# A change to a kernel

A Trainium2 kernel in raw Bass. Each change is traced through the code before it is run; then its result is given, and at the end why.

## The inputs

From the reference program:

~~~python
D_MODEL = 2048
BATCH = 1
SEQ = 512
DEPTH = 1
D_HEAD = 64
N_ATTN_HEADS = D_MODEL // 256
D_VALUE = 2 * D_HEAD
ATTN_WIDTH = N_ATTN_HEADS * D_VALUE
CONV_WIDTH = D_MODEL // 2
CONV_SIZE = 3
Q_BLOCK = 128
ROPE_THETA = 10000.0
NORM_EPS = 1e-5
DEEPNORM_ALPHA = (2.0 * DEPTH) ** 0.25
DEEPNORM_BETA = (8.0 * DEPTH) ** -0.25
SEG_WIDTHS = (ATTN_WIDTH, ATTN_WIDTH, ATTN_WIDTH, ATTN_WIDTH,
              CONV_WIDTH, CONV_WIDTH, CONV_WIDTH, CONV_WIDTH,
              D_MODEL, D_MODEL)
IN_WIDTH = sum(SEG_WIDTHS)
SEG_SPLITS = tuple(int(v) for v in np.cumsum(SEG_WIDTHS)[:-1])
kernel_name = "hybrid_diffattn_shortconv_gated_deepnorm"
_drawn_inputs = setup_inputs
def setup_inputs(seed: int = 0) -> dict:
    key = jax.random.key(seed)
    ks = jax.random.split(key, 20)
    f32 = jnp.float32
    L, D = DEPTH, D_MODEL
    nrm = lambda k, shape: jax.random.normal(k, shape, f32)
    x = nrm(ks[0], (BATCH, SEQ, D))
    c = nrm(ks[1], (BATCH, D))
    positions = jnp.broadcast_to(jnp.arange(SEQ, dtype=jnp.int32), (BATCH, SEQ))
    w_mod = nrm(ks[2], (L, D, 3 * D)) * (0.2 * D ** -0.5)
    b_mod = nrm(ks[3], (L, 3 * D)) * 0.02
    col_scale = jnp.concatenate([
        jnp.full((w,), DEEPNORM_BETA if i in (2, 6) else 1.0, f32)
        for i, w in enumerate(SEG_WIDTHS)])
    w_in = nrm(ks[4], (L, D, IN_WIDTH)) * (D ** -0.5) * col_scale
    lq1 = nrm(ks[5], (L, D_HEAD)) * 0.1
    lk1 = nrm(ks[6], (L, D_HEAD)) * 0.1
    lq2 = nrm(ks[7], (L, D_HEAD)) * 0.1
    lk2 = nrm(ks[8], (L, D_HEAD)) * 0.1
    subln_gain = 1.0 + 0.02 * nrm(ks[9], (L, D_VALUE))
    conv_w = nrm(ks[10], (L, CONV_SIZE, CONV_WIDTH)) * (CONV_SIZE ** -0.5)
    w_proj_a = nrm(ks[11], (L, ATTN_WIDTH, D)) * (DEEPNORM_BETA * ATTN_WIDTH ** -0.5)
    w_proj_b = nrm(ks[12], (L, CONV_WIDTH, D)) * (DEEPNORM_BETA * CONV_WIDTH ** -0.5)
    w_out = nrm(ks[13], (L, D, D)) * (DEEPNORM_BETA * D ** -0.5)
    ln_gain = 1.0 + 0.02 * nrm(ks[14], (L, D))
    ln_bias = 0.02 * nrm(ks[15], (L, D))
    return {"x": x, "c": c, "positions": positions, "w_mod": w_mod, "b_mod": b_mod,
            "w_in": w_in, "lambda_q1": lq1, "lambda_k1": lk1, "lambda_q2": lq2,
            "lambda_k2": lk2, "subln_gain": subln_gain, "conv_w": conv_w,
            "w_proj_a": w_proj_a, "w_proj_b": w_proj_b, "w_out": w_out,
            "ln_gain": ln_gain, "ln_bias": ln_bias}
def setup_inputs(seed=0):
    import zlib
    import numpy as np
    out = dict(_drawn_inputs(seed))
    spreads = {}
    factors = {'b_mod': 8.0,
     'lambda_q1': 200.0,
     'lambda_k1': 8.0,
     'lambda_q2': 8.0,
     'lambda_k2': 8.0,
     'subln_gain': 111.29,
     'conv_w': 4.026,
     'w_proj_a': 3.367,
     'w_proj_b': 4.109,
     'ln_gain': 21.425,
     'ln_bias': 21.331}
    for name, (base, spread) in spreads.items():
        noise = np.random.default_rng([zlib.crc32(name.encode()), seed]).standard_normal(out[name].shape)
        drawn = base * np.exp(spread * noise) if base else spread * noise
        out[name] = __import__('jax').numpy.asarray(drawn.astype(out[name].dtype))
    for name, factor in factors.items():
        out[name] = (out[name] * factor).astype(out[name].dtype)
    return out
~~~

## The kernel

This version passes the check below. Parts that the changes do not touch are left out, as marked.

~~~python
from contextlib import ExitStack
import itertools
import numpy as np
import concourse.bass as bass
from concourse import mybir
F32 = mybir.dt.float32
F32R = mybir.dt.float32r
I32 = mybir.dt.int32
ALU = mybir.AluOpType
ACT = mybir.ActivationFunctionType
AX = mybir.AxisListType
P = 128
D = 2048
T = 512
KT = D // P
HEADS = 8
DH = 64
SEG = 1024
NT = T // P
COLS = 512
GATE_A, GATE_B = 8 * SEG, 8 * SEG + D
EPS = 1e-5
ALPHA = 2.0 ** 0.25
LAMBDA_INIT = 0.8 - 0.6
BIG = 3.0e38
RAW_START = 4
BASE = 1
GROUPS = 8
G_COLS = 2 * P
MOD_CHUNKS = 4
MOD_STEPS = 4
SCALE_SLOTS = 8
SHIFT_SLOTS = 4
SHIFTS = D // COLS
SCALE_STEPS = GROUPS * MOD_CHUNKS * MOD_STEPS
Y_PARTS = (((0, 1024), (1024, 2048)),) * (NT - 1) + (((0, 1024), (1024, 1664), (1664, 2048)),)
Y_COUNT = tuple(itertools.accumulate(len(parts) for parts in Y_PARTS))
SHARED = 2
LEAD = 3
SLOTS = 4
HC_HALVES, HC_BLOCKS = 16, 2
MERGE_HALVES, MERGE_BLOCKS = 12, 2
OUT_HALVES, OUT_BLOCKS = 8, 1
MERGES = D // COLS
G2 = GROUPS * 2 + 2
Q0 = G2 + 8
HEAD0 = Q0 + 8
FIRST_BLOCKS = 2
G_TILES = 3
SPILLED = 12
ENDS = SPILLED // 4
A0, A_BLOCK0 = HEAD0 + HEADS * HC_HALVES - HC_HALVES // 2, FIRST_BLOCKS + HEADS * HC_BLOCKS
A_END0 = A0 + MERGE_HALVES
A_END_BLOCK = A_BLOCK0 + MERGE_BLOCKS
B0, B_BLOCK0 = A_END0 + 4 * ENDS, A_END_BLOCK + ENDS
BIAS_PIECES = 6
SHIFT_BEFORE = (G2 + 1, G2 + 4, G2 + 7, Q0 + 3)
O0, O_BLOCK0 = B0 + MERGES * MERGE_HALVES, B_BLOCK0 + MERGES * MERGE_BLOCKS
HALVES = O0 + (D // COLS) * OUT_HALVES
PHASE_TILES = ((3, 2), (1, 0))
SCORE_AT = {(0, 3): (0, 0), (0, 2): (1, 0), (1, 3): (2, 0), (1, 2): (3, 0),
            (0, 1): (0, 0), (0, 0): (0, 256), (1, 1): (1, 0), (1, 0): (1, 256)}
TURNED_AT = {3: (0, 0), 2: (1, 0), 0: (1, 384), 1: (2, 0)}
PROB_AT = {3: 0, 2: 512, 0: 896, 1: 1024}
PACKED = 1280
C_IDENT, C_MASK, C_FREQ, C_SIGN, C_WIDTH = 0, 128, 256, 257, 258
def constants():
    c = np.zeros((P, C_WIDTH), np.float32)
    c[:, C_IDENT:C_IDENT + P] = np.eye(P)
    q, k = np.meshgrid(np.arange(P), np.arange(P), indexing="ij")
    c[:, C_MASK:C_MASK + P] = np.where(k <= q, BIG, -BIG)
    freq = (10000.0 ** (-np.arange(0, DH, 2) / DH)).astype(np.float32)
    c[:, C_FREQ] = np.tile(freq, 4)
    c[:, C_SIGN] = np.where((np.arange(P) // 32) % 2 == 0, -1.0, 1.0)
    return c
def decoder_block(nc, x, xT, cT, positions, w_mod, b_mod, b_cols, w_in, lams, gain, conv_w, w_tail,
                  ln_gain, ln_bias, consts, out):
    ctx = ExitStack()
    with ctx:
        def sb(name, shape, dt=F32, scope=None):
            return (scope or ctx).enter_context(nc.sbuf_tensor(name, shape, dt))
        def sem(name):
            return ctx.enter_context(nc.semaphore(name))
        cst = sb("cst", [P, C_WIDTH])
        c_col = sb("c_col", [P, KT])
        b_col = sb("b_col", [P, 2 * KT])
# ... lines 87 to 101 left out
        raw = sb("raw", [P, 2, 4, COLS])
# ... lines 103 to 109 left out
        def stage(name_shapes):
            scope = ExitStack()
            made = [sb(n, s, d, scope) for n, s, d in name_shapes]
            scope.close()
            return made
# ... lines 115 to 145 left out
        acc = ctx.enter_context(nc.psum_tensor("acc", [P, 4, COLS], F32))
        sc = ctx.enter_context(nc.psum_tensor("sc", [P, 3, 512], F32))
        misc = ctx.enter_context(nc.psum_tensor("misc", [P, 512], F32))
        g_raw = nc.dram_tensor("g_raw", (SPILLED * P, T), F32, kind="Internal").ap().rearrange(
            "(n p) t -> p n t", p=P)
        def scale_in(c):
            at = (c % SCALE_SLOTS) * MOD_STEPS * G_COLS
            return w_mod_in[:, at:at + MOD_STEPS * G_COLS].rearrange("p (k c) -> p k c", k=MOD_STEPS)
        def shift_in(d):
            at = (d % SHIFT_SLOTS) * MOD_STEPS * COLS
            return w_mod_in[:, at:at + MOD_STEPS * COLS].rearrange("p (k c) -> p k c", k=MOD_STEPS)
        def scores(m, t, first, last):
            b, c0 = SCORE_AT[m, t]
            return misc[:, c0 + first:c0 + last] if b == 3 else sc[:, b, c0 + first:c0 + last]
        ident = cst[:, C_IDENT:C_IDENT + P]
        mask = cst[:, C_MASK:C_MASK + P]
        b_in = sem("b_in")
        small_in = sem("small_in")
        ones_set = sem("ones_set")
        c_in = sem("c_in")
        first_x = sem("first_x")
        first_raw = sem("first_raw")
        first_hi = sem("first_hi")
        first_lo = sem("first_lo")
        first_sums = sem("first_sums")
        b_ready = sem("b_ready")
        sums_ready = sem("sums_ready")
        x_landed = [sem(f"x_landed{g}") for g in range(GROUPS)]
        bias_in = sem("bias_in")
        sums_clear = sem("sums_clear")
        scale_landed = [sem(f"scale_landed{s}") for s in range(SCALE_SLOTS)]
        shift_landed = [sem(f"shift_landed{s}") for s in range(SHIFT_SLOTS)]
        mod_step = sem("mod_step")
        shift_ready = sem("shift_ready")
        u2_full = sem("u2_full")
        u2_lo_ready = sem("u2_lo_ready")
        sc_drained = sem("sc_drained")
        g_stored = [sem(f"g_stored{n}") for n in range(4)]
# ... lines 184 to 190 left out
        mod_ready = sem("mod_ready")
# ... lines 192 to 196 left out
        raw_landed = [sem("raw_landed0"), sem("raw_landed1")]
        hi_ready = sem("hi_ready")
        lo_ready = sem("lo_ready")
        half_done = sem("half_done")
# ... lines 201 to 228 left out
        step = sem("step")
# ... lines 230 to 233 left out
        SMALL = 5
        block = ctx.enter_context(nc.Block())
        @block.gpsimd
        def _(pool):
            def store(n, first, tiles, source):
                pool.dma_start(g_raw[:, first:first + tiles, :], source).then_inc(g_stored[n], 16)
            for n in range(4):
                pool.wait_ge(bank_drained[n], 1 + BASE)
# ... lines 242 to 249 left out
            def gate_piece(i, m):
                pool.wait_ge(gate_free, i * 4 + (m + 1))
                pool.dma_start(gate_in[:, :],
                               w_mod[bass.ds(i * (2 * P) + (m // 2) * P, P),
                                     2 * D + (m % 2) * (D // 2):2 * D + (m % 2 + 1) * (D // 2)]
                               ).then_inc(gate_landed, 16)
            def bias_piece(i, j):
                pool.wait_ge(bias_free, i * BIAS_PIECES + (j + 3))
                pool.dma_start(bias_w[:, :],
                               w_in[bass.ds(i * (2 * P) + (j // 3) * P, P),
                                    GATE_A + (j % 3) * COLS:GATE_A + (j % 3 + 1) * COLS]
                               ).then_inc(bias_landed, 16)
            pool.wait_ge(u2_lo_ready, KT)
            with pool.Fori(0, HEADS) as i:
                for m in range(4):
# ... lines 265 to 274 left out
        def _(sp):
            def wait_raw(i, per, u):
                sp.wait_ge(lo_ready, i * (2 * per) + (2 * (u - 1) + RAW_START))
            def head_unit(s, col, raw_slot):
                rows = w_in[s * 4 * P:(s + 1) * 4 * P, 0:4 * SEG]
                quarter(rows, col, raw_slot)
            def conv_unit(s, col, raw_slot):
                rows = w_in[s * 4 * P:(s + 1) * 4 * P, 4 * SEG:8 * SEG]
                quarter(rows, col, raw_slot)
            def quarter(rows, col, raw_slot, tiles=4):
                view = rows.rearrange("(k p) (g c) -> p k g c", p=P, g=4)
                for k in range(tiles):
                    sp.dma_start(raw[:, raw_slot, k, :].rearrange("p (g c) -> p g c", g=4),
                                 view[:, k, :, bass.ds(col, P)]).then_inc(raw_landed[raw_slot], 16)
            def first_tile(k):
                sp.dma_start(x_in[:, k, :], xT[k * P:(k + 1) * P, :]).then_inc(x_landed[0] if k else first_x, 16)
                row = w_in[k * P:(k + 1) * P, GATE_A:GATE_A + (4 + G_TILES) * P]
                landed, each = (raw_landed[0], 32) if k else (first_raw, 16)
                sp.dma_start(raw[:, 0, k, :], row[:, 0:COLS]).then_inc(landed, each)
                sp.dma_start(raw[:, 0, 2 + k, 0:G_TILES * P], row[:, COLS:COLS + G_TILES * P]).then_inc(landed, each)
            def scale_chunk(c):
                g, n = divmod(c, MOD_CHUNKS)
                if c >= SCALE_SLOTS:
                    sp.wait_ge(mod_step, MOD_STEPS * (c - SCALE_SLOTS + 1))
                if SCALE_SLOTS <= c < SCALE_SLOTS + MOD_CHUNKS:
                    sp.wait_ge(first_sums, c - SCALE_SLOTS + 1)
                rows = w_mod[n * MOD_STEPS * P:(n + 1) * MOD_STEPS * P, D + g * G_COLS:D + (g + 1) * G_COLS]
                sp.dma_start(scale_in(c), rows.rearrange("(k p) c -> p k c", p=P)
                             ).then_inc(scale_landed[c % SCALE_SLOTS], 16)
            def shift_chunk(d):
                j, n = divmod(d, MOD_CHUNKS)
                if d < SHIFT_SLOTS:
                    sp.wait_ge(mod_step, SCALE_STEPS - MOD_STEPS * (SCALE_SLOTS - 2 * d - 2))
                else:
                    sp.wait_ge(mod_step, SCALE_STEPS + MOD_STEPS * (d - SHIFT_SLOTS + 1))
                rows = w_mod[n * MOD_STEPS * P:(n + 1) * MOD_STEPS * P, j * COLS:(j + 1) * COLS]
                sp.dma_start(shift_in(d), rows.rearrange("(k p) c -> p k c", p=P)
                             ).then_inc(shift_landed[d % SHIFT_SLOTS], 16)
            def plain_unit(w, r, col, i, per, unit):
                wait_raw(i, per, unit)
                sp.dma_start(raw[:, unit % 2], w[r * 4 * P:(r + 1) * 4 * P, bass.ds(col, COLS)].rearrange(
                    "(k p) c -> p k c", p=P)).then_inc(raw_landed[unit % 2], 64)
            def x_pair(g):
                sp.dma_start(x_in[:, 2 * g:2 * g + 2, :],
                             xT[g * 2 * P:(g + 1) * 2 * P, :].rearrange("(k p) t -> p k t", p=P)
                             ).then_inc(x_landed[g], 16)
            def pair_unit(g):
                if g >= 2:
                    wait_raw(0, 0, g)
                rows = w_in[g * 2 * P:(g + 1) * 2 * P, GATE_A:GATE_A + (4 + G_TILES) * P].rearrange(
                    "(k p) c -> p k c", p=P)
                sp.dma_start(raw[:, g % 2, 0:2, :], rows[:, :, 0:COLS]).then_inc(raw_landed[g % 2], 32)
                sp.dma_start(raw[:, g % 2, 2:4, 0:G_TILES * P], rows[:, :, COLS:COLS + G_TILES * P]
                             ).then_inc(raw_landed[g % 2], 32)
            for n in range(MOD_CHUNKS):
                scale_chunk(n)
            first_tile(0)
            first_tile(1)
            for n in range(MOD_CHUNKS):
                scale_chunk(MOD_CHUNKS + n)
            x_pair(1)
            pair_unit(1)
            for g in range(2, GROUPS):
                scale_chunk(g * MOD_CHUNKS)
                scale_chunk(g * MOD_CHUNKS + 1)
                x_pair(g)
                scale_chunk(g * MOD_CHUNKS + 2)
                pair_unit(g)
                scale_chunk(g * MOD_CHUNKS + 3)
            wait_raw(0, 0, GROUPS)
            sp.dma_start(raw[:, 0, :, :].rearrange("p a (b c) -> p (a b) c", c=P),
                         w_in[:, GATE_A + (4 + G_TILES) * P:GATE_A + (5 + G_TILES) * P].rearrange(
                             "(k p) c -> p k c", p=P)).then_inc(raw_landed[0], 64)
            def gate_unit(r):
                plain_unit(w_in, r, GATE_A + 2 * COLS, 0, 0, G2 // 2 + r)
            def first_unit(r):
                wait_raw(0, 0, Q0 // 2 + r)
                head_unit(r, 0, (Q0 // 2 + r) % 2)
# ... lines 353 to 356 left out
            shift_chunk(3)
            sp.dma_start(cst[:, :], consts).then_inc(small_in, 16)
            sp.dma_start(sin[:, :].bitcast(I32), positions.broadcast_to([P, T])).then_inc(small_in, 16)
            sp.dma_start(conv_col[:, :], conv_w).then_inc(small_in, 16)
            sp.dma_start(gain_col[:, :], gain).then_inc(small_in, 16)
            sp.dma_start(lam_in[:, :, :].rearrange("p a d -> p (a d)"),
                         lams.broadcast_to([P, 4 * DH])).then_inc(small_in, 16)
# ... lines 364 to 408 left out
            for t in range(NT):
                for n, (c0, c1) in enumerate(Y_PARTS[t]):
                    sp.wait_ge(y_ready, Y_COUNT[t] - len(Y_PARTS[t]) + n + 1)
                    sp.dma_start(out[t * P:(t + 1) * P, c0:c1], res[:, t, c0:c1]).then_inc(stored, 16)
            sp.wait_ge(stored, 16 * Y_COUNT[-1])
        @block.scalar
        def _(act):
            def copy(dst, src):
                return act.activation(dst, src, ACT.Copy)
            def round_raw(f, i, per):
                unit = f // 2
                act.wait_ge(raw_landed[unit % 2], i * (16 * per) + 64 * (unit // 2 + 1))
                width = G_TILES * P if f < 2 * GROUPS and f % 2 else COLS
                copy(w_hi[:, f % SLOTS, :, 0:width],
                     raw[:, unit % 2, 2 * (f % 2):2 * (f % 2) + 2, 0:width]).then_inc(hi_ready, 1)
            def round_at(first, i, per, s):
                act.wait_ge(half_done, i * per + (first + s - LEAD + BASE))
                round_raw(first + s, i, per)
            def drain_head(i, z_done):
# ... lines 428 to 435 left out
                copy(v_f[:, :], acc[:, 2, :]).then_inc(bank_drained[2], 1)
                act.wait_ge(half_done, z_done)
                copy(z_a[:, :], acc[:, 3, :])
                act.activation(e_a[:, :], acc[:, 3, :], ACT.Exp, scale=-1.0
                               ).then_inc(bank_drained[3], 1)
                for n, (plain, turned) in enumerate(((q_raw, q_rot), (k_raw, k_rot))):
# ... lines 442 to 445 left out
                    ins.then_inc(qk_swapped, 1)
            act.dma_start(c_col[:, :], cT).then_inc(c_in, 16)
            act.dma_start(b_col[:, :], b_cols).then_inc(b_in, 16)
            act.sem_inc(rms_ready, BASE)
            act.wait_ge(ones_set, 1)
            act.wait_ge(b_in, 16)
            act.activation(b_col[:, KT:2 * KT], b_col[:, KT:2 * KT], ACT.Identity, bias=one_col[:, 0:1]
                           ).then_inc(b_ready, 1)
            def scaled_hi(k):
                act.activation(act_hi[:, k, :], x_in[:, k, :], ACT.Identity,
                               scale=mod[:, KT + k:KT + k + 1]).then_inc(u_ready, 1)
            for k in range(2):
                act.wait_ge(mod_ready, k + 1)
                act.wait_ge(x_landed[0] if k else first_x, 16)
                scaled_hi(k)
                for f in range(2):
                    width = G_TILES * P if f else COLS
                    if k:
                        act.wait_ge(raw_landed[0], 64)
                    else:
                        act.wait_ge(first_raw, 32)
                    copy(w_hi[:, f, k, 0:width], raw[:, 0, 2 * f + k, 0:width]).then_inc(hi_ready if k else first_hi, 1)
            round_raw(2, 0, 0)
            round_raw(3, 0, 0)
            for g in range(1, GROUPS):
                act.wait_ge(mod_ready, g + 2)
                act.wait_ge(x_landed[g], 16)
                for k in (2 * g, 2 * g + 1):
                    scaled_hi(k)
                for f in (2 * g + 2, 2 * g + 3):
                    round_at(f, 0, 0, 0)
            def drain_gates(block, last):
                dst = gate[:, :].rearrange("p (n t) -> p n t", n=4) if block == 0 else g_out
                if block:
                    act.wait_ge(g_stored[1], 16)
                    act.wait_ge(g_stored[2], 16)
                for n in range(4):
                    if n < 3:
                        act.wait_ge(bank_full[n], block + 1)
                    else:
                        act.wait_ge(half_done, last + 1 + BASE)
                    copy(dst[:, n, :], acc[:, n, :]).then_inc(bank_drained[n], 1)
            def add_shift(p):
                act.wait_ge(shift_ready, p // 2 + 1)
                act.wait_ge(half_done, G2 + p + 1 + BASE)
                for k in (2 * p, 2 * p + 1):
                    for dst in (act_hi, x_in):
                        ins = act.activation(dst[:, k, :], x_in[:, k, :], ACT.Identity,
                                             scale=mod[:, KT + k:KT + k + 1], bias=mod[:, k:k + 1])
                    ins.then_inc(u2_full, 1)
            round_at(G2, 0, 0, 0)
            drain_gates(0, 2 * GROUPS - 2)
            round_at(G2, 0, 0, 1)
            act.wait_ge(half_done, 2 * GROUPS + BASE)
            for n in range(G_TILES):
                ins = copy(g_out[:, n, :], sc[:, n, :])
            ins.then_inc(sc_drained, 1)
            round_at(G2, 0, 0, 2)
            round_at(G2, 0, 0, 3)
            act.wait_ge(half_done, G2 + BASE)
            copy(g_out[:, G_TILES, :], misc[:, :]).then_inc(o_drained, 1)
            round_at(G2, 0, 0, 4)
            add_shift(0)
# ... lines 509 to 589 left out
            for s in range(MERGE_HALVES):
                round_at(A0, 0, 0, s + LEAD)
                if s == 7:
                    for n in range(4):
                        if n < 3:
                            act.wait_ge(bank_full[n], A_BLOCK0 + 1)
                        else:
                            act.wait_ge(half_done, A0 + 8 + BASE)
                        act.wait_ge(y_split, HEADS)
                        act.activation(h[:, SPILLED + n, :], acc[:, n, :], ACT.Sigmoid
# ... lines 600 to 609 left out
            def merge_b(i, last=False):
                for s in range(MERGE_HALVES):
                    round_at(B0, i, MERGE_HALVES, s + LEAD)
                    if s == 7:
                        act.wait_ge(y_split, 2 * HEADS)
                        for n in range(4):
# ... lines 616 to 618 left out
                            else:
                                act.wait_ge(half_done, i * MERGE_HALVES + (B0 + 8 + BASE))
                            act.activation(sig_b[:, n, :], acc[:, n, :], ACT.Sigmoid
                                           ).then_inc(bank_drained[n], 1)
                    if last and s > 7:
                        act.wait_ge(half_done, O0 - 4 + BASE)
                        for k in range(3 * (s - 8), 3 * (s - 8) + 3):
                            copy(act_hi[:, k, :], h[:, k, :]).then_inc(h_hi_ready, 1)
# ... lines 627 to 629 left out
            for k in range(KT - 4, KT):
                act.wait_ge(h_ready, k + 1 + BASE)
                copy(act_hi[:, k, :], h[:, k, :]).then_inc(h_hi_ready, 1)
            act.wait_ge(half_done, O0 + BASE)
            act.wait_ge(h_split, KT)
            act.dma_start(res[:, :, :], x.rearrange("(t p) d -> p t d", p=P)).then_inc(late_in, 16)
            act.dma_start(ln_g[:, :], ln_gain.broadcast_to([P, D])).then_inc(late_in, 16)
# ... lines 637 to 643 left out
            for n in range(2):
                f = O0 + last * OUT_HALVES + SHARED + SLOTS + n
                act.wait_ge(raw_landed[(f // 2) % 2], 64 * (f // 4 + 1))
                copy(w_end_hi[:, n], raw[:, (f // 2) % 2, 2 * n:2 * n + 2, :]).then_inc(hi_ready, 1)
            for t in range(NT):
                act.wait_ge(var_ready, t + 1)
# ... lines 650 to 652 left out
        def _(dve):
            count = [0, 0]
            def own(ins):
                ins.then_inc(step, 1)
                count[1] += 1
            def settle(i=0, per=0):
                dve.wait_ge(step, i * per + (count[0] + count[1]))
            def close(per, times=1):
                assert per == count[1], (per, count)
                count[0] += per * times
                count[1] = 0
            def lo_half(first, i, per, s):
                dve.wait_ge(hi_ready, i * per + (first + s + 1))
                f = first + s
                width = G_TILES * P if f < 2 * GROUPS and f % 2 else COLS
                ins = dve.tensor_tensor(w_lo[:, f % SLOTS, :, 0:width],
                                        raw[:, (f // 2) % 2, 2 * (f % 2):2 * (f % 2) + 2, 0:width],
                                        w_hi[:, f % SLOTS, :, 0:width].bitcast(F32), ALU.subtract)
                ins.then_inc(lo_ready, 1)
            for events in (qk_ready, ya_done, yb_done, p_ready, h_ready, *bank_drained):
                dve.sem_inc(events, BASE)
            dve.sem_inc(lo_ready, RAW_START)
            dve.sem_inc(gate_free, 1)
            dve.sem_inc(bias_free, 3)
            own(dve.memset(eps_col[:, :], EPS))
            dve.memset(one_col[:, :], 1.0).then_inc(ones_set, 1)
            dve.wait_ge(c_in, 16)
            def sum_chunk(q, n, rows, width, sums):
                for a in range(MOD_STEPS):
                    e = MOD_STEPS * (MOD_CHUNKS * q + n) + a
                    dst = mod_sum[:, q % 2, a % sums, 0:width]
                    scale = c_col[:, MOD_STEPS * n + a:MOD_STEPS * n + a + 1]
                    if n == 0 and a < sums:
                        if q >= 2:
                            dve.wait_ge(mod_reduced, q - 1)
                        dve.tensor_scalar(dst, rows[:, a, :], scale, None, ALU.mult).then_inc(mod_step, 1)
                    else:
                        dve.wait_ge(mod_step, e + 1 - sums)
                        dve.scalar_tensor_tensor(dst, rows[:, a, :], scale, dst, ALU.mult, ALU.add
                                                 ).then_inc(mod_step, 1)
            def first_sums_of_tile_1(n):
                dve.wait_ge(scale_landed[n], 16)
                sum_chunk(0, n, scale_in(n)[:, :, P:2 * P], P, 2)
            def scale_sums(g, n):
                c = MOD_CHUNKS * g + n
                dve.wait_ge(scale_landed[c % SCALE_SLOTS], 16 * (c // SCALE_SLOTS + 1))
                sum_chunk(g, n, scale_in(c), G_COLS, 2)
                if n == MOD_CHUNKS - 1:
                    dve.wait_ge(mod_step, MOD_STEPS * MOD_CHUNKS * (g + 1))
                    both = mod_sum[:, g % 2, 0, 0:G_COLS], mod_sum[:, g % 2, 1, 0:G_COLS]
                    dve.tensor_tensor(both[0], both[0], both[1], ALU.add).then_inc(sums_ready, 1)
            def shift_sums(d):
                j, n = divmod(d, MOD_CHUNKS)
                dve.wait_ge(shift_landed[d % SHIFT_SLOTS], 16 * (d // SHIFT_SLOTS + 1))
                sum_chunk(GROUPS + j, n, shift_in(d), COLS, 1)
                if n == MOD_CHUNKS - 1:
                    dve.wait_ge(mod_step, MOD_STEPS * MOD_CHUNKS * (GROUPS + j + 1))
                    dve.sem_inc(sums_ready, 1)
            def scale_columns(cols, sums):
                dve.wait_ge(b_ready, 1)
                dve.tensor_tensor(mod[:, KT + cols.start:KT + cols.stop], sums,
                                  b_col[:, KT + cols.start:KT + cols.stop], ALU.add).then_inc(mod_ready, 1)
            def pair_columns(g):
                dve.wait_ge(mod_reduced, g + 1)
                scale_columns(slice(2 * g, 2 * g + 2), misc[:, 2 * g:2 * g + 2])
            def shift_columns(j):
                dve.wait_ge(b_in, 16)
                dve.wait_ge(mod_reduced, GROUPS + j + 1)
                four = slice(4 * j, 4 * j + 4)
                ins = dve.tensor_tensor(mod[:, four], sc[:, 0, four], b_col[:, four], ALU.add)
                ins.then_inc(shift_ready, 1)
            def tile_lo(k):
                dve.wait_ge(u_ready, k + 1)
                dve.scalar_tensor_tensor(act_lo[:, k, :], x_in[:, k, :], mod[:, KT + k:KT + k + 1],
                                         act_hi[:, k, :].bitcast(F32), ALU.mult, ALU.subtract
                                         ).then_inc(u_lo_ready, 1)
            def scaled_lo(g):
                dve.wait_ge(x_landed[g], 16)
                dve.wait_ge(mod_ready, g + 2)
                for k in (2 * g, 2 * g + 1):
                    tile_lo(k)
            def first_tile(k):
                dve.wait_ge(x_landed[0] if k else first_x, 16)
                dve.wait_ge(mod_ready, k + 1)
                tile_lo(k)
                for f in range(2):
                    width = G_TILES * P if f else COLS
                    dve.wait_ge(hi_ready if k else first_hi, f + 1)
                    dve.tensor_tensor(w_lo[:, f, k, 0:width], raw[:, 0, 2 * f + k, 0:width],
                                      w_hi[:, f, k, 0:width].bitcast(F32), ALU.subtract
                                      ).then_inc(lo_ready if k else first_lo, 1)
            def shifted_lo(p):
                for k in (2 * p, 2 * p + 1):
                    dve.wait_ge(u2_full, k + 1)
                    dve.tensor_tensor(act_lo[:, k, :], x_in[:, k, :], act_hi[:, k, :].bitcast(F32),
                                      ALU.subtract).then_inc(u2_lo_ready, 1)
            def lambda_dots():
                own(dve.tensor_tensor(lam_in[:, 0, :], lam_in[:, 0, :], lam_in[:, 1, :], ALU.mult))
                own(dve.tensor_tensor(lam_in[:, 2, :], lam_in[:, 2, :], lam_in[:, 3, :], ALU.mult))
                settle()
                own(dve.tensor_reduce(lam_dot[:, 0:1], lam_in[:, 0, :], AX.X, ALU.add))
                dve.tensor_reduce(lam_dot[:, 1:2], lam_in[:, 2, :], AX.X, ALU.add).then_inc(lam_sem, 1)
            ang, turns = gate[:, 0:T], gate[:, T:2 * T]
            def angles():
                own(dve.tensor_copy(ang, sin[:, :].bitcast(I32)))
                settle()
                own(dve.tensor_scalar(ang, ang, cst[:, C_FREQ:C_FREQ + 1], None, ALU.mult))
                settle()
# ... lines 761 to 774 left out
                dve.tensor_scalar(table[:, :], table[:, :], -3.1415925, None, ALU.max).then_inc(trig_ready, 1)
            own(dve.memset(cos[:, 0:P], 1.0 / P))
            settle()
            own(dve.tensor_copy(mean_mat[:, :], cos[:, 0:P]))
            for n in range(MOD_CHUNKS):
                first_sums_of_tile_1(n)
            dve.wait_ge(first_sums, MOD_CHUNKS)
            scale_columns(slice(0, 1), sc[:, 0, 0:1])
            dve.wait_ge(mod_reduced, 1)
            scale_columns(slice(1, 2), misc[:, 1:2])
            for k in range(2):
                first_tile(k)
            for n in range(MOD_CHUNKS):
                scale_sums(1, n)
            lo_half(2, 0, 0, 0)
            pair_columns(1)
            scaled_lo(1)
            lo_half(3, 0, 0, 0)
            scale_sums(2, 0)
            scale_sums(2, 1)
            scale_sums(2, 2)
            lo_half(4, 0, 0, 0)
            lo_half(5, 0, 0, 0)
            scale_sums(2, 3)
            for g in range(2, GROUPS - 1):
                scale_sums(g + 1, 0)
                pair_columns(g)
                scale_sums(g + 1, 1)
                scaled_lo(g)
                lo_half(2 * g + 2, 0, 0, 0)
                scale_sums(g + 1, 2)
                lo_half(2 * g + 3, 0, 0, 0)
                scale_sums(g + 1, 3)
            def lo_g(s):
                lo_half(G2, 0, 0, s)
            def lo_q(s):
                lo_half(Q0, 0, 0, s)
# ... lines 812 to 877 left out
            own(dve.tensor_scalar(sin[:, :], sin[:, :], cst[:, C_SIGN:C_SIGN + 1], None, ALU.mult))
            dve.wait_ge(u2_lo_ready, KT)
            own(dve.memset(prod[:, 0:2], 0.0))
            own(dve.memset(bias_acc[:, :], 0.0))
# ... lines 882 to 884 left out
            def bias_sum(i, j):
                dst = bias_acc[:, (j % 3) * COLS:(j % 3 + 1) * COLS]
                dve.wait_ge(bias_landed, i * (16 * BIAS_PIECES) + 16 * (j + 1))
                dve.wait_ge(bias_free, i * BIAS_PIECES + (j + 1))
                dve.scalar_tensor_tensor(dst, bias_w[:, :], mod[:, bass.ds(i * 2 + j // 3, 1)], dst,
                                         ALU.mult, ALU.add).then_inc(bias_free, 1)
            HC_STEPS = 26
            def rotate(i, settle_hc):
                dve.wait_ge(o_done, i + BASE)
                for n, (plain, turned, dst) in enumerate(((q_raw, q_rot, q_f), (k_raw, k_rot, k_f))):
                    dve.wait_ge(qk_swapped, i * 2 + n + 1)
                    own(dve.tensor_tensor(plain[:, :], plain[:, :], cos[:, :], ALU.mult))
                    own(dve.tensor_tensor(turned[:, :], turned[:, :], sin[:, :], ALU.mult))
                    settle_hc()
                    dve.tensor_tensor(dst[:, :], plain[:, :], turned[:, :], ALU.add).then_inc(qk_ready, 1)
# ... lines 900 to 1001 left out
            def split_y(y):
                for k in range(HEADS):
                    own(dve.tensor_copy(y_hi[:, k, :], y[:, k, :]))
                for k in range(HEADS):
                    dve.wait_ge(step, count[0] + count[1] - HEADS + 1 + k)
                    dve.tensor_tensor(y_lo[:, k, :], y[:, k, :], y_hi[:, k, :].bitcast(F32), ALU.subtract
                                      ).then_inc(y_split, 1)
            def gate_a(first_tile, full, full3, sigmoids=None):
                for n in range(4):
                    if n < 3:
                        dve.wait_ge(bank_full[n], full)
                    else:
                        dve.wait_ge(half_done, full3)
                    if sigmoids is not None:
                        dve.wait_ge(bank_drained[n], sigmoids)
                    else:
                        dve.wait_ge(sig_ready, first_tile + n + 1)
                    tile = h[:, first_tile + n, :]
                    dve.tensor_tensor(tile, acc[:, n, :], tile, ALU.mult).then_inc(bank_drained[n], 1)
# ... lines 1021 to 1045 left out
            def h_lo(k):
                dve.wait_ge(h_hi_ready, k + 1)
                dve.tensor_tensor(act_lo[:, k, :], h[:, k, :], act_hi[:, k, :].bitcast(F32), ALU.subtract
                                  ).then_inc(h_split, 1)
            def merge_b(i, last=False):
# ... lines 1051 to 1063 left out
                for n in range(4):
                    dve.wait_ge(bank_drained[n], i * 2 + (B_BLOCK0 + 2 + BASE))
                    tile = h[:, bass.ds(i * 4 + n, 1), :].rearrange("p a t -> p (a t)")
                    dve.tensor_tensor(tile, tile, sig_b[:, n, :], ALU.add).then_inc(h_ready, 1)
            with dve.Fori(0, MERGES - 1) as i:
                merge_b(i)
# ... lines 1070 to 1072 left out
            OUT_STEPS = 2 * NT
            def residual(i, tiles, base):
                cols = bass.ds(i * COLS, COLS)
                for t in tiles:
                    if t < 3:
                        dve.wait_ge(bank_full[t], i + (O_BLOCK0 + 1))
                    else:
                        dve.wait_ge(half_done, i * OUT_HALVES + (O0 + OUT_HALVES + BASE))
                    dve.wait_ge(h_split, KT)
                    dve.tensor_tensor(gated[:, t, :], acc[:, t, :], gate[:, cols], ALU.mult
                                      ).then_inc(bank_drained[t], 1)
# ... lines 1084 to 1088 left out
                for t in tiles:
                    dve.wait_ge(step, base + (count[0] + count[1] - (len(tiles) - 1)))
                    own(dve.bn_stats(stats[:, t, bass.ds(i, 1), :].rearrange("p a b -> p (a b)"),
                                     res[:, t, cols]))
# ... lines 1093 to 1105 left out
            for t in range(NT):
# ... lines 1107 to 1116 left out
                for c0, c1 in Y_PARTS[t]:
                    dve.scalar_tensor_tensor(res[:, t, c0:c1], res[:, t, c0:c1], rstd[:, t:t + 1],
                                             ln_b[:, c0:c1], ALU.mult, ALU.add).then_inc(y_ready, 1)
        @block.tensor
        def _(pe):
            def three(dst, a_hi, a_lo, b_hi, b_lo, first, last):
                pe.matmul(dst, a_hi, b_hi, start=first, stop=False)
                pe.matmul(dst, a_hi, b_lo, start=False, stop=False)
                return pe.matmul(dst, a_lo, b_hi, start=False, stop=last)
            def half(first, i, per, s, block0, blocks, at, n_halves, m_hi, m_lo, tokens=False):
                pe.wait_ge(lo_ready, i * per + (first + s + 1 + RAW_START))
                slot = (first + s) % SLOTS
                for n in range(4):
                    if at == 0:
                        pe.wait_ge(bank_drained[n], i * blocks + block0 + BASE)
                    for kk in range(2):
                        k = 2 * at + kk
                        cols = slice(n * P, (n + 1) * P)
                        ends = at == 0 and kk == 0, at == n_halves - 1 and kk == 1
                        if tokens:
                            ins = three(acc[:, n, :], m_hi[:, k, cols], m_lo[:, k, cols],
                                        w_hi[:, slot, kk, :], w_lo[:, slot, kk, :], *ends)
                        else:
                            ins = three(acc[:, n, :], w_hi[:, slot, kk, cols], w_lo[:, slot, kk, cols],
                                        m_hi[:, k, :], m_lo[:, k, :], *ends)
                    if n == 3:
                        ins.then_inc(half_done, 1)
                    elif at == n_halves - 1:
                        ins.then_inc(bank_full[n], 1)
            def gate_half(g):
                f = 2 * g + 1
                pe.wait_ge(lo_ready, f + 1 + RAW_START)
                for n in range(G_TILES):
                    cols = slice(n * P, (n + 1) * P)
                    for kk in range(2):
                        k = 2 * g + kk
                        ins = three(sc[:, n, :], w_hi[:, f % SLOTS, kk, cols], w_lo[:, f % SLOTS, kk, cols],
                                    act_hi[:, k, :], act_lo[:, k, :], k == 0, k == KT - 1)
                ins.then_inc(half_done, 1)
            for events in (v_turned, o_done, p_turned, scores_done, half_done):
                pe.sem_inc(events, BASE)
            pe.wait_ge(ones_set, 1)
            def reduce_sums(q, tiles, dst):
                pe.wait_ge(sums_ready, q)
                for n in range(tiles):
                    ins = pe.matmul(dst[:, n:n + 1], mod_sum[:, q % 2, 0, n * P:(n + 1) * P],
                                    one_col[:, :], start=True, stop=True)
                ins.then_inc(mod_reduced, 1)
            def first_columns():
                for n in range(MOD_CHUNKS):
                    pe.wait_ge(scale_landed[n], 16)
                    for a in range(MOD_STEPS):
                        e = MOD_STEPS * n + a
                        ins = pe.matmul(sc[:, 0, 0:1], scale_in(n)[:, a, 0:P], c_col[:, e:e + 1],
                                        start=(e == 0), stop=(e == KT - 1))
                    ins.then_inc(first_sums, 1)
                pe.wait_ge(mod_step, MOD_CHUNKS * MOD_STEPS)
                for a in range(2):
                    ins = pe.matmul(misc[:, 1:2], mod_sum[:, 0, a, 0:P], one_col[:, :], start=(a == 0), stop=(a == 1))
                ins.then_inc(mod_reduced, 1)
            def first_products(k, f, dst):
                pe.wait_ge(u_lo_ready, k + 1)
                pe.wait_ge(lo_ready if k else first_lo, (RAW_START if k else 0) + f + 1)
                for n, bank in enumerate(dst):
                    cols = slice(n * P, (n + 1) * P)
                    if f == 0 and k == 0:
                        pe.wait_ge(bank_drained[n], BASE)
                    ins = three(bank, w_hi[:, f, k, cols], w_lo[:, f, k, cols], act_hi[:, k, :], act_lo[:, k, :],
                                k == 0, False)
                if k:
                    ins.then_inc(half_done, 1)
            acc_banks = [acc[:, n, :] for n in range(4)]
            sc_banks = [sc[:, n, :] for n in range(G_TILES)]
            pe.wait_ge(c_in, 16)
            first_columns()
            first_products(0, 0, acc_banks)
            first_products(0, 1, sc_banks)
            first_products(1, 0, acc_banks)
            for g in range(1, GROUPS):
                reduce_sums(g, 2, misc[:, 2 * g:2 * g + 2])
                if g == 1:
                    first_products(1, 1, sc_banks)
                else:
                    gate_half(g - 1)
                pe.wait_ge(u_lo_ready, 2 * g + 2)
                half(0, 0, 0, 2 * g, 0, 0, g, 8, act_hi, act_lo)
            gate_half(GROUPS - 1)
            for a in range(2):
                f = G2 - 2 + a
                pe.wait_ge(lo_ready, f + 1 + RAW_START)
                tile_hi = w_hi[:, f % SLOTS].rearrange("p a (b c) -> p (a b) c", c=P)
                tile_lo = w_lo[:, f % SLOTS].rearrange("p a (b c) -> p (a b) c", c=P)
                for kk in range(8):
                    k = 8 * a + kk
                    ins = three(misc[:, :], tile_hi[:, kk, :], tile_lo[:, kk, :],
                                act_hi[:, k, :], act_lo[:, k, :], k == 0, k == KT - 1)
                ins.then_inc(half_done, 1)
            for f in range(G2, HEAD0):
                if f in SHIFT_BEFORE:
# ... lines 1216 to 1325 left out
def kernel(x, c, positions, w_mod, b_mod, w_in, lambda_q1, lambda_k1, lambda_q2, lambda_k2,
# ... lines 1327 to 1348 left out
    ins, sent = {}, {}
    for name, v in arrays.items():
        v = np.ascontiguousarray(v)
        sent[f"in_{name}"] = v
        ins[name] = nc.dram_tensor(f"in_{name}", v.shape, mybir.dt.from_np(v.dtype), kind="ExternalInput").ap()
    out = nc.dram_tensor("out", (T, D), F32, kind="ExternalOutput").ap()
# ... lines 1355 to 1358 left out
~~~

## The check

Each version is built for the chip and then run in the instruction-level simulator with its race detector on. The run must end, and the outputs must be finite and agree with the reference within bounds. A version can fail by a data race, a semaphore race, a deadlock, NaN or inf, wrong values, a read of memory that it has not written, or a refusal by the build. The simulator fills memory that was never written with NaN and refuses most reads of bytes that still belong to an earlier tile. The race detector takes semaphore waits and drains, with what follows from them, as order. Queue order serves between TensorE's matmuls and transposes, except in the row-tile case below; on another engine it does not order a compute instruction's write after an earlier compute instruction's read, whatever the distance. It also counts as data races, when nothing orders them, two engines on one PSUM bank and 32-partition quadrant, reads included; two matmuls from different row tiles of one tiling mode into one bank and quadrant; and two Pool instructions in which different Q7 cores both read or both write the same 16 partitions, the cores being counted from each operand's start partition. A wait on an engine's compute instruction covers its earlier compute instructions. Most reads of SBUF or PSUM bytes last written under another tensor's name are refused, padding included.

## Change 1, to the kernel above

~~~diff
--- before.py
+++ after.py
@@ -32,7 +32,8 @@
 SCALE_SLOTS = 8
 SHIFT_SLOTS = 4
 SHIFTS = D // COLS
-SCALE_STEPS = GROUPS * MOD_CHUNKS * MOD_STEPS
+DIRECT = 1
+SCALE_STEPS = (GROUPS * MOD_CHUNKS - DIRECT) * MOD_STEPS
 Y_PARTS = (((0, 1024), (1024, 2048)),) * (NT - 1) + (((0, 1024), (1024, 1664), (1664, 2048)),)
 Y_COUNT = tuple(itertools.accumulate(len(parts) for parts in Y_PARTS))
 SHARED = 2
@@ -164,10 +165,11 @@
         ones_set = sem("ones_set")
         c_in = sem("c_in")
         first_x = sem("first_x")
-        first_raw = sem("first_raw")
+        first_raw = [sem(f"first_raw{n}") for n in range(2)]
         first_hi = sem("first_hi")
         first_lo = sem("first_lo")
         first_sums = sem("first_sums")
+        direct_sums = sem("direct_sums")
         b_ready = sem("b_ready")
         sums_ready = sem("sums_ready")
         x_landed = [sem(f"x_landed{g}") for g in range(GROUPS)]
@@ -289,15 +291,19 @@
             def first_tile(k):
                 sp.dma_start(x_in[:, k, :], xT[k * P:(k + 1) * P, :]).then_inc(x_landed[0] if k else first_x, 16)
                 row = w_in[k * P:(k + 1) * P, GATE_A:GATE_A + (4 + G_TILES) * P]
-                landed, each = (raw_landed[0], 32) if k else (first_raw, 16)
-                sp.dma_start(raw[:, 0, k, :], row[:, 0:COLS]).then_inc(landed, each)
-                sp.dma_start(raw[:, 0, 2 + k, 0:G_TILES * P], row[:, COLS:COLS + G_TILES * P]).then_inc(landed, each)
+                for n, (c0, c1) in enumerate(((0, COLS), (COLS, (4 + G_TILES) * P))):
+                    sp.dma_start(raw[:, 0, 2 * n + k, 0:c1 - c0], row[:, c0:c1]
+                                 ).then_inc(raw_landed[0] if k else first_raw[n], 32 if k else 16)
             def scale_chunk(c):
                 g, n = divmod(c, MOD_CHUNKS)
-                if c >= SCALE_SLOTS:
-                    sp.wait_ge(mod_step, MOD_STEPS * (c - SCALE_SLOTS + 1))
-                if SCALE_SLOTS <= c < SCALE_SLOTS + MOD_CHUNKS:
-                    sp.wait_ge(first_sums, c - SCALE_SLOTS + 1)
+                before = c - SCALE_SLOTS
+                if 0 <= before < MOD_CHUNKS:
+                    sp.wait_ge(first_sums, before + 1)
+                    sp.wait_ge(mod_step, MOD_STEPS * (before + 1))
+                elif MOD_CHUNKS <= before < MOD_CHUNKS + DIRECT:
+                    sp.wait_ge(direct_sums, 1)
+                elif before >= MOD_CHUNKS + DIRECT:
+                    sp.wait_ge(mod_step, MOD_STEPS * (before + 1 - DIRECT))
                 rows = w_mod[n * MOD_STEPS * P:(n + 1) * MOD_STEPS * P, D + g * G_COLS:D + (g + 1) * G_COLS]
                 sp.dma_start(scale_in(c), rows.rearrange("(k p) c -> p k c", p=P)
                              ).then_inc(scale_landed[c % SCALE_SLOTS], 16)
@@ -329,12 +335,17 @@
             for n in range(MOD_CHUNKS):
                 scale_chunk(n)
             first_tile(0)
+            scale_chunk(MOD_CHUNKS)
             first_tile(1)
-            for n in range(MOD_CHUNKS):
+            for n in range(1, MOD_CHUNKS):
                 scale_chunk(MOD_CHUNKS + n)
             x_pair(1)
             pair_unit(1)
-            for g in range(2, GROUPS):
+            for n in range(MOD_CHUNKS):
+                scale_chunk(2 * MOD_CHUNKS + n)
+            x_pair(2)
+            pair_unit(2)
+            for g in range(3, GROUPS):
                 scale_chunk(g * MOD_CHUNKS)
                 scale_chunk(g * MOD_CHUNKS + 1)
                 x_pair(g)
@@ -463,7 +474,7 @@
                     if k:
                         act.wait_ge(raw_landed[0], 64)
                     else:
-                        act.wait_ge(first_raw, 32)
+                        act.wait_ge(first_raw[f], 16)
                     copy(w_hi[:, f, k, 0:width], raw[:, 0, 2 * f + k, 0:width]).then_inc(hi_ready if k else first_hi, 1)
             round_raw(2, 0, 0)
             round_raw(3, 0, 0)
@@ -677,12 +688,14 @@
             own(dve.memset(eps_col[:, :], EPS))
             dve.memset(one_col[:, :], 1.0).then_inc(ones_set, 1)
             dve.wait_ge(c_in, 16)
-            def sum_chunk(q, n, rows, width, sums):
+            def steps_before(q):
+                return MOD_STEPS * (MOD_CHUNKS * q - (DIRECT if q > 1 else 0))
+            def sum_chunk(q, n, rows, width, sums, first=0):
                 for a in range(MOD_STEPS):
-                    e = MOD_STEPS * (MOD_CHUNKS * q + n) + a
+                    e = steps_before(q) + MOD_STEPS * (n - first) + a
                     dst = mod_sum[:, q % 2, a % sums, 0:width]
                     scale = c_col[:, MOD_STEPS * n + a:MOD_STEPS * n + a + 1]
-                    if n == 0 and a < sums:
+                    if n == first and a < sums:
                         if q >= 2:
                             dve.wait_ge(mod_reduced, q - 1)
                         dve.tensor_scalar(dst, rows[:, a, :], scale, None, ALU.mult).then_inc(mod_step, 1)
@@ -696,9 +709,9 @@
             def scale_sums(g, n):
                 c = MOD_CHUNKS * g + n
                 dve.wait_ge(scale_landed[c % SCALE_SLOTS], 16 * (c // SCALE_SLOTS + 1))
-                sum_chunk(g, n, scale_in(c), G_COLS, 2)
+                sum_chunk(g, n, scale_in(c), G_COLS, 2, DIRECT if g == 1 else 0)
                 if n == MOD_CHUNKS - 1:
-                    dve.wait_ge(mod_step, MOD_STEPS * MOD_CHUNKS * (g + 1))
+                    dve.wait_ge(mod_step, steps_before(g + 1))
                     both = mod_sum[:, g % 2, 0, 0:G_COLS], mod_sum[:, g % 2, 1, 0:G_COLS]
                     dve.tensor_tensor(both[0], both[0], both[1], ALU.add).then_inc(sums_ready, 1)
             def shift_sums(d):
@@ -706,7 +719,7 @@
                 dve.wait_ge(shift_landed[d % SHIFT_SLOTS], 16 * (d // SHIFT_SLOTS + 1))
                 sum_chunk(GROUPS + j, n, shift_in(d), COLS, 1)
                 if n == MOD_CHUNKS - 1:
-                    dve.wait_ge(mod_step, MOD_STEPS * MOD_CHUNKS * (GROUPS + j + 1))
+                    dve.wait_ge(mod_step, steps_before(GROUPS + j + 1))
                     dve.sem_inc(sums_ready, 1)
             def scale_columns(cols, sums):
                 dve.wait_ge(b_ready, 1)
@@ -715,6 +728,12 @@
             def pair_columns(g):
                 dve.wait_ge(mod_reduced, g + 1)
                 scale_columns(slice(2 * g, 2 * g + 2), misc[:, 2 * g:2 * g + 2])
+            def add_direct_sums():
+                dve.wait_ge(b_ready, 1)
+                dve.wait_ge(direct_sums, 1)
+                own(dve.tensor_tensor(b_col[:, KT + 2:KT + 4], misc[:, 2 * KT:2 * KT + 2], b_col[:, KT + 2:KT + 4],
+                                      ALU.add))
+                settle()
             def shift_columns(j):
                 dve.wait_ge(b_in, 16)
                 dve.wait_ge(mod_reduced, GROUPS + j + 1)
@@ -784,18 +803,18 @@
             scale_columns(slice(1, 2), misc[:, 1:2])
             for k in range(2):
                 first_tile(k)
-            for n in range(MOD_CHUNKS):
+            for n in range(DIRECT, MOD_CHUNKS):
+                if n == MOD_CHUNKS - 1:
+                    add_direct_sums()
                 scale_sums(1, n)
+            pair_columns(1)
             lo_half(2, 0, 0, 0)
-            pair_columns(1)
             scaled_lo(1)
             lo_half(3, 0, 0, 0)
-            scale_sums(2, 0)
-            scale_sums(2, 1)
-            scale_sums(2, 2)
+            for n in range(MOD_CHUNKS):
+                scale_sums(2, n)
             lo_half(4, 0, 0, 0)
             lo_half(5, 0, 0, 0)
-            scale_sums(2, 3)
             for g in range(2, GROUPS - 1):
                 scale_sums(g + 1, 0)
                 pair_columns(g)
@@ -1143,16 +1162,17 @@
                         ins.then_inc(half_done, 1)
                     elif at == n_halves - 1:
                         ins.then_inc(bank_full[n], 1)
-            def gate_half(g):
+            def gate_half(g, tiles=range(G_TILES)):
                 f = 2 * g + 1
                 pe.wait_ge(lo_ready, f + 1 + RAW_START)
-                for n in range(G_TILES):
+                for n in tiles:
                     cols = slice(n * P, (n + 1) * P)
                     for kk in range(2):
                         k = 2 * g + kk
                         ins = three(sc[:, n, :], w_hi[:, f % SLOTS, kk, cols], w_lo[:, f % SLOTS, kk, cols],
                                     act_hi[:, k, :], act_lo[:, k, :], k == 0, k == KT - 1)
-                ins.then_inc(half_done, 1)
+                if n == G_TILES - 1:
+                    ins.then_inc(half_done, 1)
             for events in (v_turned, o_done, p_turned, scores_done, half_done):
                 pe.sem_inc(events, BASE)
             pe.wait_ge(ones_set, 1)
@@ -1188,16 +1208,30 @@
             acc_banks = [acc[:, n, :] for n in range(4)]
             sc_banks = [sc[:, n, :] for n in range(G_TILES)]
             pe.wait_ge(c_in, 16)
+            def direct_columns():
+                pe.wait_ge(mod_ready, 2)
+                for k in range(2):
+                    for n in range(DIRECT):
+                        pe.wait_ge(scale_landed[MOD_CHUNKS + n], 16)
+                        for a in range(MOD_STEPS):
+                            e = MOD_STEPS * n + a
+                            ins = pe.matmul(misc[:, 2 * KT + k:2 * KT + k + 1],
+                                            scale_in(MOD_CHUNKS + n)[:, a, k * P:(k + 1) * P], c_col[:, e:e + 1],
+                                            start=(e == 0), stop=(e == DIRECT * MOD_STEPS - 1))
+                ins.then_inc(direct_sums, 1)
             first_columns()
             first_products(0, 0, acc_banks)
+            direct_columns()
             first_products(0, 1, sc_banks)
             first_products(1, 0, acc_banks)
             for g in range(1, GROUPS):
+                if g == 2:
+                    gate_half(1, (0,))
                 reduce_sums(g, 2, misc[:, 2 * g:2 * g + 2])
                 if g == 1:
                     first_products(1, 1, sc_banks)
                 else:
-                    gate_half(g - 1)
+                    gate_half(g - 1, (1, 2) if g == 2 else range(G_TILES))
                 pe.wait_ge(u_lo_ready, 2 * g + 2)
                 half(0, 0, 0, 2 * g, 0, 0, g, 8, act_hi, act_lo)
             gate_half(GROUPS - 1)
~~~

### Trace

1. Hunks in order.
 - `DIRECT = 1`; `SCALE_STEPS` falls from 128 to 124.
 - `first_raw` becomes two semaphores; `direct_sums` is new.
 - SP `first_tile` signals `first_raw[n]` per piece; `scale_chunk` gets new waits.
 - SP order: chunk 4 goes between the first tiles; chunks 8-11 go before `x_pair(2)`.
 - ACT waits on `first_raw[f]`.
 - DVE: `steps_before`, a `first` argument in `sum_chunk`, and two end waits in the new terms.
 - DVE `add_direct_sums` adds `misc[:, 32:34]` into `b_col[:, 18:20]`.
 - DVE order: chunk 4 is skipped, `pair_columns(1)` goes before `lo_half(2)`, and group 2's sums are contiguous.
 - PE: `gate_half` takes tiles; `direct_columns` writes `misc` columns 32 and 33; gate tile 0 of pair 1 moves before `reduce_sums(2)`.

2. Do the `mod_step` numbers agree with the steps issued? Tile 1 of group 0 gives e = 0..15. Group 1 has `steps_before(1)` = 16 and runs n = 1..3, so e = 16 + 4(n-1) + a, which is 16..27. Its end wait is `steps_before(2)` = 4*(8-1) = 28. Group 2 starts at 28 and ends at 44. Group 7 ends at `steps_before(8)` = 124 = `SCALE_STEPS`. Shift 0 then takes 124..139 and waits for 140. The sequence has no gap.

3. Is the accumulator of group 1 initialised, given that n = 0 never runs? `if n == first and a < sums` with first = 1 sends a = 0 and 1 of chunk 5 to `tensor_scalar`. At a = 2, e = 18, and the wait is `e + 1 - sums` = 17, met once e = 16 has finished. That is the writer of the same half. The scale column remains `MOD_STEPS * n + a`, so chunk 5 still multiplies c columns 4..7.

4. Slot reuse on SP.
 - Chunks 8-11 have before = 0..3: `first_sums` covers the PE reads, and `mod_step` 4, 8, 12, 16 covers the DVE reads.
 - Chunk 12 overwrites slot 4, whose chunk 4 only `direct_columns` reads; `direct_sums` rises on its last matmul.
 - Chunk 13 waits for 4*(5+1-1) = 20, the end of chunk 5 (e = 16..19).
 - Chunk 31 has before = 23 and waits for 92. Chunk 23 is group 5, n = 3: 76 + 16 = 92.
 - Shift 0 covers scale slots 0 and 1 and waits for 124 - 24 = 100; chunk 25 ends at 92 + 8 = 100. Shift 3 waits for 124.
Every overwrite waits for the exact last reader.

5. Landing counts: slot 4 gets 16 from chunk 4 and 32 in all from chunk 12. PE waits for 16, and chunk 12 is issued only after `direct_sums`, so the two DMAs are never in flight together. The DMA page of the Trainium skill says only the full increment of 16 means that the data landed, and 16 is what is awaited. DVE's `scale_sums(3, 0)` waits for 16*(12//8+1) = 32.

6. First tile's raw pieces: n = 0 writes `raw[:, 0, k, 0:512]`, n = 1 writes `raw[:, 0, 2 + k, 0:384]`. ACT reads index `2 * f + k` with widths 512 and 384 after `first_raw[f]` reaches 16. For k = 1 both pieces add 32 to `raw_landed[0]`, making the awaited 64. DVE reads the k = 0 pieces only after `first_hi`, which follows ACT's waits.

7. `misc` as a shared bank. DVE reads `misc[:, 1:2]` in `scale_columns(slice(1, 2), ...)`, which raises `mod_ready` to 2; `direct_columns` opens with `pe.wait_ge(mod_ready, 2)`, so PE does not write during that read. DVE reads columns 32:34 after `direct_sums`. The next PE write there is `reduce_sums(1)`, waiting for `sums_ready` 1; that increment is in `scale_sums(1, 3)`, after `add_direct_sums` and its `settle()`. `reduce_sums(2)` waits for `sums_ready` 2, issued by DVE after `pair_columns(1)` read columns 2:4; a wait covers the earlier instructions. No two engines overlap on the bank.

8. Accumulation in `misc`: column 32 gets four matmuls, start at e = 0 and stop at e = 3, before column 33's start. The PSUM page of the Trainium skill states that `first_mm` clears the bits over the whole bank and quadrants but leaves data. Column 32 is finished by then, and the start in `reduce_sums(1)` harms no data either. Other open groups lie in `acc` and `sc`.

9. Values: chunk 4 holds rows 0..511 of scale columns 256..511; slice k gives mod columns KT+2+k. The result goes into `b_col[:, KT+2:KT+4]`, which already holds bias + 1 after `b_ready`. `pair_columns(1)` adds chunks 5-7 from `misc[:, 2:4]` to that. Each chunk is counted once. The operands of the new `tensor_tensor` are one PSUM tensor and one SBUF tensor, both fp32, in place, legal on VectorE.

10. Is the new `b_col` write ordered with its reader on the same engine? The Vector page of the Trainium skill warns that the DRAIN does not make read-after-write safe without a semaphore. `settle()` waits on `step` for the full count including this `own`. `scale_columns` of tiles 0 and 1 reads only columns KT and KT+1, and shifts read 0:KT. ACT's in-place write precedes `b_ready`.

11. `own` adds one to `count[1]`. A later `close(per)` asserts equality; the close for the preamble lies among lines left out (882 to 884 may hold it), so nothing can be concluded about it. Similarly, left-out lines might use `mod_step`; none is printed.

12. PE split at g = 2: `gate_half(1, (0,))` needs `lo_ready` 8, four halves, with `lo_half(3)` issued before group 2's sums on DVE. It reads `act_hi/lo` tiles 2 and 3, already awaited by `pe.wait_ge(u_lo_ready, 2 * g + 2)` = 4 at g = 1. It raises no `half_done`, since n = 0; the call with (1, 2) ends at n = 2 and does. Slot 3's refill, f = 7, waits for `half_done` 7-3+1 = 5, which needs that increment. The count and its order are as before.

13. Deadlock, by first trips.
 - PE `direct_columns` needs `mod_ready` 2 and chunk 4; neither depends on later PE work, as `mod_reduced` 1 comes from `first_columns`.
 - DVE before `scale_sums(1, 3)` needs `direct_sums`, which follows `first_products(0, 0)`; that needs `first_lo` 1 and `u_lo_ready` 1 from DVE's earlier `first_tile(0)`.
 - `pair_columns(1)` needs `mod_reduced` 2: PE passes `first_products(1, 0)` on `lo_ready` 5, then `sums_ready` 1.
 - SP: chunks 8-11 need only group 0's work; `pair_unit(2)` needs `lo_ready` 6, from the first tile 1; chunk 15 needs 28; `pair_unit(3)` needs 8, from `lo_half(3)`.
 - DVE `lo_half(4)` needs ACT's f = 4: `half_done` 2 and `raw_landed[0]` 128, from `pair_unit(2)`; f = 5 needs `half_done` 3 from `first_products(1, 1)`.
 - DVE `pair_columns(2)` needs `mod_reduced` 3, and PE gets there on `lo_ready` 8 and `sums_ready` 2, both earlier on DVE.
A middle trip, g = 4, keeps the old DVE and SP order with waits shifted consistently. No cycle appears.

14. Weighing: no race, cycle or misplaced value was found. The riskiest new access is PE's write of `misc[:, 32:34]` beside DVE's use of that bank; `pe.wait_ge(mod_ready, 2)` closes one side, and `settle()` before the `sums_ready` increment the other. The remaining risk is the unseen step accounting. The forecast is a pass.

Verdict before the run: it passes the check (chance of passing: 90 in 100).

### Result

The version passed the check. It also gave the right result on a Trainium2 chip.

## Why change 1 passed

A near version failed with a data race:

~~~text
PsumBankConflict: PSUM bank conflict (core 0): PE WRITE(misc) and the earlier DVE READ(misc) both use PSUM bank 7, partitions 0-31, and nothing orders them: the earlier instruction is DVE instruction #42 and engine PE is only synchronized with DVE instructions through #41.
Prior Instruction I-1669 : DVE TensorTensor wait:S[direct_sums]>=1 out=[dt.float32@b_col_set+18:[[32, 128], [1, 2]]] in=[dt.float32@misc_set+32:[[512, 128], [1, 2]], dt.float32@b_col_set+18:[[32, 128], [1, 2]]] op=AluOpType.add  update:S[step]++1
[cut]
~~~

From that version to this one:

~~~diff
--- before.py
+++ after.py
@@ -805,6 +805,7 @@
                 first_tile(k)
             for n in range(DIRECT, MOD_CHUNKS):
+                if n == MOD_CHUNKS - 1:
+                    add_direct_sums()
                 scale_sums(1, n)
-            add_direct_sums()
             pair_columns(1)
             lo_half(2, 0, 0, 0)
@@ -1162,8 +1163,8 @@
                     elif at == n_halves - 1:
                         ins.then_inc(bank_full[n], 1)
-            def gate_half(g):
+            def gate_half(g, tiles=range(G_TILES)):
                 f = 2 * g + 1
                 pe.wait_ge(lo_ready, f + 1 + RAW_START)
-                for n in range(G_TILES):
+                for n in tiles:
                     cols = slice(n * P, (n + 1) * P)
                     for kk in range(2):
@@ -1171,5 +1172,6 @@
                         ins = three(sc[:, n, :], w_hi[:, f % SLOTS, kk, cols], w_lo[:, f % SLOTS, kk, cols],
                                     act_hi[:, k, :], act_lo[:, k, :], k == 0, k == KT - 1)
-                ins.then_inc(half_done, 1)
+                if n == G_TILES - 1:
+                    ins.then_inc(half_done, 1)
             for events in (v_turned, o_done, p_turned, scores_done, half_done):
                 pe.sem_inc(events, BASE)
@@ -1208,4 +1210,5 @@
             pe.wait_ge(c_in, 16)
             def direct_columns():
+                pe.wait_ge(mod_ready, 2)
                 for k in range(2):
                     for n in range(DIRECT):
@@ -1223,9 +1226,11 @@
             first_products(1, 0, acc_banks)
             for g in range(1, GROUPS):
+                if g == 2:
+                    gate_half(1, (0,))
                 reduce_sums(g, 2, misc[:, 2 * g:2 * g + 2])
                 if g == 1:
                     first_products(1, 1, sc_banks)
                 else:
-                    gate_half(g - 1)
+                    gate_half(g - 1, (1, 2) if g == 2 else range(G_TILES))
                 pe.wait_ge(u_lo_ready, 2 * g + 2)
                 half(0, 0, 0, 2 * g, 0, 0, g, 8, act_hi, act_lo)
~~~

The easiest break is PSUM bank 7, `misc`: PE writes columns 2:4 in `reduce_sums(1)`, and DVE reads columns 32:34 in `add_direct_sums`. The rule is in the message and the PSUM page: two engines may not use one bank and quadrant unordered, whatever the columns.

PE's write waits only for `pe.wait_ge(sums_ready, q)` with q = 1. That increment comes at the end of `scale_sums(1, 3)`. This version calls `add_direct_sums()` at `if n == MOD_CHUNKS - 1:`, before that `scale_sums`, and its `settle()` ends the read first. So the wait covers the read.

The near version called it after the loop, after the increment. PE could then pass on `sums_ready` 1 while the add still read `misc`. The message fits: the earlier access is DVE #42, `wait:S[direct_sums]>=1`, reading `misc_set+32`, and PE is "only synchronized with DVE instructions through #41", likely the `tensor_tensor` that raises `sums_ready`. The PE instruction is not named; `reduce_sums(1)` is likely.

The added `pe.wait_ge(mod_ready, 2)` does not close this pair: it covers DVE's earlier read of column 1. There, `first_products(0, 0)` already waits on `u_lo_ready` and `first_lo`, which DVE raises after that read. The move alone was not run.

The trace in hindsight. The forecast was right. Step 7 decided it: it placed the `sums_ready` 1 increment "after `add_direct_sums` and its `settle()`", the order the near version lacked. Recounted: 28 and 124 for `mod_step`, 92 for chunk 31, 100 for shift 0, 8 for the early gate tile's `lo_ready`, and 5 for the refill of f = 7. The `mod_ready` wait in steps 7 and 14 does hold, though the waits in `first_products(0, 0)` order that read as well. Step 11 left the `close(per)` count open on left-out lines; the build and run settle it, along with unseen uses of `mod_step`.

To carry over. When a change adds a VectorE read of a PSUM bank that TensorE writes again, find the increment that releases TensorE's next write and check that the read stands before it on VectorE, and that the increment is on a compute instruction or follows a wait that covers the read, even when the columns differ.
